# A change to a kernel

A Trainium2 kernel in raw Bass. Each change is traced through the code before it is run; then its result is given, and at the end why.

## The inputs

From the reference program:

~~~python
D_MODEL = 1024
BATCH = 1
SEQ = 1024
DEPTH = 2
SSM_WIDTH = D_MODEL // 2
SSM_GROUP = 16
SSM_GROUPS = SSM_WIDTH // SSM_GROUP
SSM_STATE = 64
DT_MIN = 1e-3
DT_MAX = 1e-1
N_HEADS = 8
QK_NOPE = 64
QK_ROPE = 32
QK_DIM = QK_NOPE + QK_ROPE
V_DIM = 64
Q_LORA = 256
KV_LORA = 128
ROPE_BASE = 10000.0
Q_BLOCK = 128
D_FF = -(-8 * D_MODEL // (3 * 256)) * 256
N_MOD = 6
EPS = 1e-6
IN_SIZES = (SSM_WIDTH, Q_LORA, KV_LORA, QK_ROPE, D_MODEL, D_MODEL)
IN_COLS = SSM_WIDTH + Q_LORA + KV_LORA + QK_ROPE + 2 * D_MODEL
kernel_name = "hybrid_s5_mla_adaln_trunk"
~~~

The reference program's inputs, by name, type and shape:

~~~text
x: float32 [1, 1024, 1024]
c: float32 [1, 1024]
positions: int32 [1, 1024]
w_ada: float32 [2, 1024, 6144]
b_ada: float32 [2, 6144]
norm1_g: float32 [2, 1024]
w_in: float32 [2, 1024, 2976]
ssm_a_re: float32 [2, 32, 64]
ssm_a_im: float32 [2, 32, 64]
ssm_log_dt: float32 [2, 32]
ssm_b_re: float32 [2, 32, 64, 16]
ssm_b_im: float32 [2, 32, 64, 16]
ssm_c_re: float32 [2, 32, 16, 64]
ssm_c_im: float32 [2, 32, 16, 64]
ssm_d: float32 [2, 512]
w_glu: float32 [2, 512, 512]
b_glu: float32 [2, 512]
w_a_out: float32 [2, 512, 1024]
q_norm_g: float32 [2, 256]
w_uq: float32 [2, 256, 768]
kv_norm_g: float32 [2, 128]
w_uk: float32 [2, 128, 512]
w_uv: float32 [2, 128, 512]
w_b_out: float32 [2, 512, 1024]
w_out: float32 [2, 1024, 1024]
norm2_g: float32 [2, 1024]
w_gate: float32 [2, 1024, 2816]
w_up: float32 [2, 1024, 2816]
w_down: float32 [2, 2816, 1024]
final_g: float32 [1024]
~~~

## The kernel

This version passes the check below. Parts that the changes do not touch are left out, as marked.

~~~python
from contextlib import ExitStack
import math
import numpy as np
import concourse.bass as bass
from concourse import mybir
from concourse.alu_op_type import AluOpType as ALU
ACT = mybir.ActivationFunctionType
F32 = mybir.dt.float32
F32R = mybir.dt.float32r
BF16 = mybir.dt.bfloat16
I32 = mybir.dt.int32
P = 128
# ... lines 13 to 27 left out
    def __init__(self, sem, per_layer, before=0):
        self.sem, self.per_layer, self.before = sem, per_layer, before
    def at(self, l, n):
        return l * self.per_layer + (n + self.before)
# ... lines 32 to 67 left out
def trunk(nc, x, c, positions, pos_q, row_consts, state_space, rope_const, w_ada, w_in, w_glu, w_a_out, w_uq, w_uk, w_uv,
# ... lines 69 to 71 left out
    KT = D // P
    TT = SEQ // P
    HALF = SEQ // 2
# ... lines 75 to 81 left out
    FT = w_gate.shape[2] // P
# ... lines 83 to 93 left out
    U_GLU = 32
    U_MERGE = 34
    U_OUT = 42
# ... lines 97 to 112 stand in the diff
    u_dram = nc.dram_tensor("u_scratch", (G, M, CH, NC), F32, kind="Internal").ap()
    y_dram = nc.dram_tensor("y_scratch", (G, M, CH, NC), F32, kind="Internal").ap()
    mask_dram = nc.dram_tensor("mask_scratch", (P, TT, SEQ), BF16, kind="Internal").ap()
# ... lines 116 to 119 left out
    with ctx:
# ... lines 121 to 137 left out
        mod = sb("mod", [P, 6, KT])
# ... lines 139 to 152 left out
        whi = sb("whi", [P, 2, 1024], F32R)
        wlo = sb("wlo", [P, 2, 1024], F32R)
# ... lines 155 to 265 left out
        blocks = sb("blocks", [P, 8, HALF])
# ... lines 267 to 278 left out
        hid_hi, hid_lo = (hid_hi_even, hid_hi_odd), (hid_lo_even, hid_lo_odd)
        place(0)
        e1_hi = sb("e1_hi", [P, 4, HALF], F32R)
# ... lines 282 to 287 left out
        e3_hi = sb("e3_hi", [P, 4, HALF], F32R)
# ... lines 289 to 306 left out
        half = sb("half", [P, SEQ])
# ... lines 308 to 312 left out
        ps = ctx.enter_context(nc.psum_tensor("ps", [P, 8, 512], F32))
# ... lines 314 to 316 left out
        def count(name, per_layer, before=0, credit=0):
            counter = Count(ctx.enter_context(nc.semaphore(name)), per_layer, before + credit)
            if credit:
                credits.append((counter, credit))
            return counter
# ... lines 322 to 421 left out
        glu_mul = count("glu_mul", 4, credit=1)
# ... lines 423 to 425 left out
        mg_free = count("mg_free", KT, credit=2)
# ... lines 427 to 430 left out
        wo_ev = count("wo_ev", KT + 2, credit=2)
        blocks_loaded = [count(f"block{s}_loaded", 16 * LAST) if s not in (0, 6) else
                         count(f"block{s}_loaded", 16 * FT) for s in (0, 1, 2, 3, 6, 7)]
        blocks_loaded[4:4] = (None, None)
# ... lines 435 to 442 stand in the diff
        e_hi = count("e_hi", 16)
# ... lines 444 to 450 stand in the diff
        hid_ready = count("hid_ready", 2 * FT)
        dn_mm = count("dn_mm", 6 * (LAST - 1) + 14)
        dn_ev = count("dn_ev", KT * (LAST + 1), credit=KT)
# ... lines 454 to 485 left out
        KR = kr_pieces()
        def block_number(f, name):
            if f == 1:
# ... lines 489 to 500 stand in the diff
        def block_view(tile, s, j=None):
            view = tile[:, s // 2, (s % 2) * HALF:(s % 2 + 1) * HALF]
            return view if j is None else view[:, j * P:(j + 1) * P]
        def block_hi_part(act, l, f, name, i=0):
            s, r = block_slot(f, name), RAW_SLOT[name]
# ... lines 506 to 512 stand in the diff
                act.wait_ge(slot_used[s].sem, slot_used[s].at(l, block_free(f, name)) + SLOT_STEP[s] * i)
            act.activation(block_view(whi, s), blocks[:, r, :], ACT.Copy).then_inc(block_hi.sem, 1)
        def block_lo_part(pool, l, f, name, i=0):
            s, r = block_slot(f, name), RAW_SLOT[name]
# ... lines 517 to 527 stand in the diff
                last = act.activation(dst(whi[:, s, :]), src(raw[:, s, :]), ACT.Copy)
            last.then_inc(w_hi_done.sem, 1)
        def split_lo(pool, l, n, q=0, pieces=PLAIN):
            s = n % 2
            pool.wait_ge(w_hi_done.sem, w_hi_done.at(l, n + 1) + 2 * q)
            for dst, src in pieces:
                last = pool.tensor_tensor(dst(wlo[:, s, :]), src(raw[:, s, :]), dst(whi[:, s, :].bitcast(F32)),
                                          ALU.subtract)
# ... lines 536 to 543 left out
        def products(pe, outs, w_h, w_l, xs, first, last):
            for o, (x_h, _) in zip(outs, xs):
                pe.matmul(o, w_h, x_h, start=first, stop=False)
            for o, (_, x_l) in zip(outs, xs):
                pe.matmul(o, w_h, x_l, start=False, stop=False)
            return [pe.matmul(o, w_l, x_h, start=False, stop=last) for o, (x_h, _) in zip(outs, xs)]
# ... lines 550 to 588 left out
        def half_cols(t):
            return slice(t * HALF, (t + 1) * HALF)
        def tile_products(pe, s, bank, hi, lo, kts, n_cols=P, col=0, first=True, last=True):
# ... lines 592 to 594 left out
            for wk, xk in kts:
                end = products(pe, [ps[:, bank, :], ps[:, bank + 1, :]], view_h[:, wk, col:col + P],
# ... lines 597 to 798 left out
                        rows = bass.ds((tile - 1 + name.endswith("END")) * P, P)
# ... lines 800 to 872 left out
        def _(pool):
# ... lines 874 to 886 left out
            for l in range(DEPTH):
# ... lines 888 to 1007 left out
                def e_lo_part(m, j):
                    wait(pool, e_hi, l, 4 * (m - 1) + j + 1)
                    value, hi, lo = ((t_late[:, j, :], e2_hi[:, j, :], e2_lo[:, j, :]),
                                     (t_late[:, 4 + j, :], e3_hi[:, j, :], e3_lo[:, j, :]),
                                     (t_low[:, j, :], h_hi[:, j, half_cols(1)], h_lo[:, j, half_cols(1)]))[m - 2]
                    pool.tensor_tensor(lo, value, hi.bitcast(F32), ALU.subtract).then_inc(e_ready.sem, 1)
# ... lines 1014 to 1020 stand in the diff
                for j in range(3):
                    e_lo_part(2, j)
                block_lo_part(pool, l, 1, "DN1")
                e_lo_part(2, 3)
# ... lines 1025 to 1041 stand in the diff
                    if k == 4 and l + 1 < DEPTH:
                        split_lo(pool, l + 1, U_U)
                    add_squares(l + 1, 0, 1, k)
        @block.tensor
        def _(pe):
            pe.wait_ge(pool_const.sem, 2)
            def mean_squares(l, o):
                occ, half = divmod(o, 2)
                wait(pe, sq_added[half], l, (KT - 1) * (occ + 1))
                for t in range(4 * half, 4 * half + 4):
                    last = pe.matmul(ps[:, 6, t:t + 1], sq_sum[:, t * P:(t + 1) * P], mean_col[:, :],
                                     start=True, stop=True)
                last.then_inc(sq_mm.sem, 1)
            def norm_scale(l, o):
                half = o % 2
                wait(pe, rstd_ready, l, o + 1)
                for t in range(4):
                    last = pe.matmul(ps[:, 4 + half, t * P:(t + 1) * P],
                                     rstd[:, 0, 4 * half + t:4 * half + t + 1].broadcast_to([P, P]), ident[:, 0:P],
                                     start=True, stop=True)
                last.then_inc(rb_mm.sem, 1)
            for half in range(2):
                if half:
                    wait(pe, std_ready, 0, 1)
                for k in range(KT):
                    pe.wait_ge(sq_ready[half].sem, k + 1)
                    for t in range(4):
# ... lines 1069 to 1071 left out
                        if t == 2 and k == KT - 1:
                            last.then_inc(sq_added[half].sem, 1)
                    if k == KT - 1:
                        last.then_inc(sq_mm.sem, 1)
                    elif k:
                        last.then_inc(sq_added[half].sem, 1)
                    if half and k == 3:
                        norm_scale(0, 0)
            for l in range(DEPTH):
                def u_products(k, steps):
# ... lines 1082 to 1084 left out
                    for ct, t in steps:
                        bank = U_BANK[ct][t]
                        if k == 0 and bank < 4:
                            wait(pe, dn_ev, l, bank - 3)
# ... lines 1089 to 1144 left out
                def s5_part(h):
                    b, part = divmod(h - S5_LAG[l], 4)
                    if 0 <= b < 8 and part != 2:
                        (batch_transposes, batch_states, None, batch_outputs)[part](b)
                def half_unit(u, b, half):
                    end = tile_products(pe, u % 2, b, h_hi, h_lo, [(k, k) for k in range(4 * half, 4 * half + 4)],
# ... lines 1151 to 1197 left out
                def queries(kind, i, t, bank):
# ... lines 1199 to 1201 left out
                    for k in range(2):
                        end = products(pe, [ps[:, bank, :]], w_h[:, k * P:(k + 1) * P], w_l[:, k * P:(k + 1) * P],
# ... lines 1204 to 1298 left out
                for a in range(2):
                    unit_ready(pe, l, U_GLU + a)
                    for kts in (Y_ORDER[:2], Y_ORDER[2:]) if a == 0 else (Y_ORDER,):
                        if a == 0:
                            wait(pe, y_ready, l, 2 if kts[0] == 0 else 4)
                        for nn in range(2):
                            if 2 * a + nn == 3:
                                wait(pe, o_sum, l, 4 * PAIRS)
                            for k in kts:
                                end = glu_products(a, nn, k)
                            if kts[-1] == Y_ORDER[-1]:
                                end[1].then_inc((glu_mm, unit_used)[nn].sem, 1)
                for t in range(KT):
# ... lines 1312 to 1320 left out
                    for k in range(4):
                        if t == 0:
                            wait(pe, yg_ready, l, k + 1)
                        end = tile_products(pe, j, 4 * j, yg_hi, yg_lo, [(k, k)], first=(k == 0), last=(k == 3))
                    end[1].then_inc(unit_used.sem, 1)
                for n in range(KT - 2):
                    unit_ready(pe, l, U_OUT + n)
                    wait(pe, wo_ev, l, n - 1)
                    for k in range(KT):
                        if n == 0:
                            wait(pe, mg_ready, l, KT if k == KT - 1 else KT - 1)
                        end = tile_products(pe, n % 2, 2 * (n % 2), mg_hi, mg_lo, [(k, k)],
                                            first=(k == 0), last=(k == KT - 1))
                    end[1].then_inc(unit_used.sem, 1)
# ... lines 1335 to 1357 left out
                def block_ready(f, name, i):
                    pe.wait_ge(block_lo.sem, block_lo.at(l, block_number(f, name) + 1) + 18 * i)
                def block_product(f, name, i, banks):
                    block_ready(f, name, i)
                    s, bank = block_slot(f, name), ps[:, banks + BANK[name], :]
                    opens, added = name in ("A11", "S1", "S2", "S3"), name in ("A12", "A22", "S4")
                    for j, (x_h, x_l) in enumerate(FACTORS[name]):
                        w_h, w_l = block_view(whi, s, j), block_view(wlo, s, j)
                        pe.matmul(bank, w_h, x_h, start=opens and j == 0, stop=False, skip_group_check=added)
                        pe.matmul(bank, w_h, x_l, start=False, stop=False, skip_group_check=added)
                        end = pe.matmul(bank, w_l, x_h, start=False, stop=(j == 3), skip_group_check=added)
                    end.then_inc(slot_used[s].sem, 1)
                def down_tiles(f, i, banks, tiles):
                    side = (f - 1) % 2
                    for d in tiles:
                        if d == 0:
                            pe.wait_ge(hid_ready.sem, hid_ready.at(l, 2 * f) + 4 * i)
                        if d % 4 == 0:
                            block_ready(f, "DN1" if d else "DN0", i)
                        s = block_slot(f, "DN1" if d >= 4 else "DN0")
                        if d >= 2:
                            pe.wait_ge(dn_ev.sem, dn_ev.at(l, KT * (f - 1) + d - 1) + 2 * KT * i)
                        b = banks + 2 * (d % 2)
                        end = products(pe, [ps[:, b, :], ps[:, b + 1, :]], block_view(whi, s, d % 4),
                                       block_view(wlo, s, d % 4),
                                       [(hid_hi[side][:, half_cols(t)], hid_lo[side][:, half_cols(t)]) for t in range(2)],
                                       True, True)
                        end[1].then_inc((slot_used[s] if d % 4 == 3 else dn_mm).sem, 1)
                def ffn_unit(f, i=0):
                    up_banks, down_banks = 4 * (f % 2), 4 - 4 * (f % 2)
                    pe.wait_ge(dn_ev.sem, dn_ev.at(l, KT * (f - 2) + 7) + 2 * KT * i)
                    block_product(f, "A11", i, up_banks)
                    if f == 2:
                        wait(pe, e1_ready, l, 4)
                    pe.wait_ge(dn_ev.sem, dn_ev.at(l, KT * (f - 1)) + 2 * KT * i)
# ... lines 1393 to 1402 stand in the diff
                    down_tiles(f, i, down_banks, (4, 5))
                    if f == 2:
                        wait(pe, e_ready, l, 12)
                    pe.wait_ge(c_sum.sem, c_sum.at(l, 5 * (f - 2) + 2) + 10 * i)
                    block_product(f, "A22", i, up_banks)
                    down_tiles(f, i, down_banks, (6, 7))
                    pe.wait_ge(c_sum.sem, c_sum.at(l, 5 * (f - 2) + 3) + 10 * i)
                    block_product(f, "S4", i, up_banks)
                def plain_part(name, t):
                    if t == 0:
                        block_ready(1, name, 0)
                    s, k = PLAIN_SLOT[name], 4 * (name in ("A12", "A22"))
                    bank = ps[:, 4 + t + 2 * (name in ("A21", "A22")), :]
                    for j in range(4):
                        w_h, w_l, cols_ = block_view(whi, s, j), block_view(wlo, s, j), half_cols(t)
                        pe.matmul(bank, w_h, h_hi[:, k + j, cols_], start=k + j == 0, stop=False)
                        pe.matmul(bank, w_h, h_lo[:, k + j, cols_], start=False, stop=False)
                        end = pe.matmul(bank, w_l, h_hi[:, k + j, cols_], start=False, stop=k + j == KT - 1)
                    if name == "A22":
                        end.then_inc(slot_used[3].sem, 1)
                    elif t:
                        end.then_inc(slot_used[s].sem, 3 if name == "A21" else 1)
                def plain_unit():
                    for name in ("A11", "A12"):
                        for t in range(2):
                            plain_part(name, t)
                    down_tiles(1, 0, 0, (0, 1))
                    plain_part("A21", 0)
                    down_tiles(1, 0, 0, (2, 3))
                    plain_part("A21", 1)
                    down_tiles(1, 0, 0, (4, 5))
# ... lines 1434 to 1484 stand in the diff
                            unit_ready(pe, l, U_FFN + w_i)
                        wait(pe, h_ready, l, KT * (2 + t) + k + 1)
                        last = tile_half(pe, w_i, 2 * w_i + t, t, h_hi, h_lo, k, k == 0, k == KT - 1)
                        if t and k == 3:
                            last.then_inc(slot_used[2 * w_i].sem, 1)
# ... lines 1490 to 1494 left out
                mean_squares(l, 3)
# ... lines 1496 to 1526 left out
        def _(act):
# ... lines 1528 to 1534 left out
            def square(l, occ, t, k, tile=None):
                wait(act, sq_added[t], l, (KT - 1) * occ + (max(k - 2, 1) if k >= 2 else 0))
                act.activation(sq_ring[:, 2 * t + k % 2, :], x_sb[:, k if tile is None else tile, half_cols(t)], ACT.Square)\
                    .then_inc(sq_ready[t].sem, 1)
            def norm_std(l, o):
                t = 4 * (o % 2)
                wait(act, sq_mm, l, o + 1)
                act.activation(std[:, 0, t:t + 4], ps[:, 6, t:t + 4], ACT.Sqrt, bias=eps_col[:, :])\
                    .then_inc(std_ready.sem, 1)
# ... lines 1544 to 1578 left out
            for l in range(DEPTH):
# ... lines 1580 to 1635 left out
                def s5_part(h):
                    b, part = divmod(h - S5_LAG[l], 4)
# ... lines 1638 to 1804 left out
                for part, tiles in enumerate((slice(0, 2), slice(2, KT))):
                    act.dma_start(x_sb[:, tiles, :], xs_dram[:, tiles, :]).then_inc(x_back[part].sem, 16)
                for n in range(KT - 2):
                    split_hi(act, l, U_OUT + n + 2)
                    wait(act, wo_ev, l, n + 1)
                    if n == 0:
                        for part in x_back:
                            wait(act, part, l, 16)
# ... lines 1813 to 1835 left out
                def e_hi_part(m, j):
# ... lines 1837 to 1842 left out
                    elif j == 0:
                        wait(act, slot_used[2], l, 4)
# ... lines 1845 to 1847 left out
                def first_silu(t):
# ... lines 1849 to 1851 left out
                    act.activation(s_half[:, t, :], ps[:, t, :], ACT.Silu).then_inc(silu_done.sem, 1)
                def plain_silu(t):
                    if t == 0:
                        wait(act, slot_used[1], l, 1)
                    wait(act, hid_ready, l, t + 1)
                    act.activation(s_half[:, t, :], ps[:, 4 + t, :], ACT.Silu).then_inc(silu_done.sem, 1)
                def hid_hi_part(f, t, i=0):
                    act.wait_ge(hid_mul.sem, hid_mul.at(l, 2 * f + t + 1) + 4 * i)
                    if t == 0 and f >= 2:
                        act.wait_ge(slot_used[3].sem, slot_used[3].at(l, 2 * f - 2) + 4 * i)
                    elif t == 0 and f == 1:
                        wait(act, e_ready, l, 12)
                    copy(hid_hi[f % 2][:, half_cols(t)], s_half[:, t, :]).then_inc(hid_hi_done.sem, 1)
                def gate_silu(f, i, up_banks):
                    act.wait_ge(slot_used[2].sem, slot_used[2].at(l, 3 * f - 1) + 6 * i)
# ... lines 1867 to 1873 stand in the diff
                    act.wait_ge(c_sum.sem, c_sum.at(l, 5 * (f - 2)) + 10 * i)
                    copy(c_part[:, 0, :], ps[:, up_banks, :]).then_inc(p1_copied.sem, 1)
                def ffn_unit(f, i=0):
                    up_banks = 4 * (f % 2)
                    p1_copy(f, i, up_banks)
# ... lines 1879 to 1890 stand in the diff
                for k in range(KT):
                    hidden_hi(l, 3, k)
                    if k == 4:
                        block_hi_part(act, l, 1, "A11")
                for name in ("A21", "A12"):
                    block_hi_part(act, l, 1, name)
                for t in range(2):
                    first_silu(t)
                block_hi_part(act, l, 1, "A22")
                for j in range(4):
                    e_hi_part(1, j)
                for t in range(2):
                    hid_hi_part(0, t)
                block_hi_part(act, l, 1, "DN0")
                for j in range(3):
                    e_hi_part(2, j)
                block_hi_part(act, l, 1, "DN1")
# ... lines 1908 to 1910 left out
                for t in range(2):
                    plain_silu(t)
# ... lines 1913 to 1921 stand in the diff
                with act.Fori(0, (LAST - 3) // 2) as i:
                    for f in (2, 3):
# ... lines 1924 to 1948 stand in the diff
                norm_rows(l + 1, 0)
                for k in range(3):
                    if l + 1 < DEPTH:
                        hidden_hi(l + 1, 0, k)
                    last_square(1, 5 + k)
                if l + 1 < DEPTH:
                    split_hi(act, l + 1, U_U + 1)
            norm_std(DEPTH, 1)
            norm_rows(DEPTH, 1)
        @block.vector
        def _(dve):
            def lo_of(out, value, hi):
                return dve.tensor_tensor(out, value, hi.bitcast(F32), ALU.subtract)
# ... lines 1962 to 1971 left out
            def ada_product(l, n, m, rows=ada_raw, factors=c_bc):
# ... lines 1973 to 1975 left out
                row_products(mod[:, m, k:k + 1], rows[:, k % 2, :], factors[:, :]).then_inc(ada_used.sem, 1)
            def modulation(l, n, m, bias):
                wait(dve, ada_used, l, KT * (n + 1))
                apart(dve)
                dve.tensor_tensor(mod[:, m, :], mod[:, m, :], bias, ALU.add).then_inc(mod_ready.sem, 1)
# ... lines 1981 to 2055 left out
            def hidden_scaled(l, o, k):
                cols_, n = half_cols(o % 2), h_number(o, k)
# ... lines 2058 to 2063 left out
            def hidden_lo(l, o, k):
                cols_, n = half_cols(o % 2), h_number(o, k)
# ... lines 2066 to 2077 left out
            for l in range(DEPTH):
# ... lines 2079 to 2216 left out
                t0, t1, t2 = (z_tmp[:, t, :, :] for t in range(3))
# ... lines 2218 to 2277 left out
                def head_sum(M):
                    i, m = divmod(M, 4)
                    rows, cols_ = slice(64 * (m // 2), 64 * (m // 2) + 64), half_cols(m % 2)
# ... lines 2281 to 2381 left out
                                dve.wait_ge(block_lo.sem, block_lo.at(l, block_number(f - 1, "S1") + 1) + 18 * i)
# ... lines 2383 to 2387 left out
                                dve.wait_ge(block_lo.sem, block_lo.at(l, block_number(f - 1, "S4") + 1) + 18 * i)
# ... lines 2389 to 2395 left out
                            dve.wait_ge(block_lo.sem, block_lo.at(l, block_number(f, "S2") + 1) + 18 * i)
                            sum_ = dve.tensor_tensor(s2, a12, s2, ALU.subtract)
                        sum_.then_inc(block_sum.sem, 1)
                def last_out(n, t):
                    x_tile = x_sb[:, n, half_cols(t)]
# ... lines 2401 to 2409 left out
                dve.tensor_tensor(sh_step[:, :], mod[:, 3, 4:KT], mod[:, 3, 0:4], ALU.subtract).then_inc(sh_ready.sem, 1)
# ... lines 2411 to 2427 left out
                def upper_sums(j):
# ... lines 2429 to 2431 left out
                    dve.scalar_tensor_tensor(t22, t22, shift, t_low[:, j, :], ALU.add, ALU.subtract).then_inc(e_sum.sem, 1)
# ... lines 2433 to 2435 left out
                def hid_product(f, t, factor, i=0):
                    dve.wait_ge(silu_done.sem, silu_done.at(l, 2 * f + t + 1) + 4 * i)
                    dve.tensor_tensor(s_half[:, t, :], s_half[:, t, :], factor, ALU.mult).then_inc(hid_mul.sem, 1)
                def hid_lo_part(f, t, i=0):
                    dve.wait_ge(hid_hi_done.sem, hid_hi_done.at(l, 2 * f + t + 1) + 4 * i)
                    lo_of(hid_lo[f % 2][:, half_cols(t)], s_half[:, t, :], hid_hi[f % 2][:, half_cols(t)])\
                        .then_inc(hid_ready.sem, 1)
                def down_part(f, banks, tiles, i=0):
                    for d in tiles:
                        if d % 4 < 3:
                            dve.wait_ge(dn_mm.sem, dn_mm.at(l, 6 * (f - 1) + d - d // 4 + 1) + 12 * i)
                        elif f == 1:
                            s = PLAIN_SLOT["DN1" if d == 7 else "DN0"]
                            dve.wait_ge(slot_used[s].sem, slot_used[s].at(l, 3 - s))
                        else:
                            dve.wait_ge(slot_used[3].sem, slot_used[3].at(l, 2 * (f - 1) + d // 4 + 1) + 4 * i)
                        dve.wait_ge(dn_ev.sem, dn_ev.at(l, KT * (f - 2) + d + 1) + 2 * KT * i)
                        dve.scalar_tensor_tensor(x_sb[:, d, :], pair(banks + 2 * (d % 2)), mod[:, 5, d:d + 1], x_sb[:, d, :],
                                                 ALU.mult, ALU.add).then_inc(dn_ev.sem, 1)
                t1, t3, u21 = (c_part[:, n, :] for n in range(3))
                def summed(f, n, i):
                    dve.wait_ge(c_sum.sem, c_sum.at(l, 5 * (f - 2) + n) + 10 * i)
                def sum_b(f, i, up_banks):
                    dve.wait_ge(slot_used[2].sem, slot_used[2].at(l, 3 * f) + 6 * i)
                    dve.tensor_tensor(t1, t1, ps[:, up_banks + 1, :], ALU.add).then_inc(c_sum.sem, 1)
                def sum_c_d(f, i, up_banks):
                    dve.wait_ge(slot_used[0].sem, slot_used[0].at(l, 2 * f + 1) + 4 * i)
                    summed(f, 1, i)
                    dve.tensor_tensor(t3, t1, ps[:, up_banks + 2, :], ALU.add).then_inc(c_sum.sem, 1)
                    summed(f, 2, i)
                    dve.tensor_tensor(t3, t3, ps[:, up_banks + 3, :], ALU.add).then_inc(c_sum.sem, 1)
# ... lines 2467 to 2485 stand in the diff
                    block_sums(f + 1, SUMS[2:3], i)
                    up_first(f, i, up_banks)
                    down_part(f, down_banks, (6, 7), i)
                    hid_lo_part(f, 0, i)
                    gate_second(f, i, up_banks)
                    hid_product(f, 1, t3, i)
# ... lines 2492 to 2498 left out
                def first_low(j):
                    wait(dve, e_hi, l, j + 1)
                    lo_of(e1_lo[:, j, :], t_low[:, j, :], e1_hi[:, j, :]).then_inc(e1_ready.sem, 1)
# ... lines 2502 to 2504 left out
                    hid_lo_part(0, t)
                wait(dve, sh_ready, l, 1)
                wait(dve, e1_sum, l, 4)
# ... lines 2508 to 2518 stand in the diff
                hid_lo_part(1, 0)
                wait(dve, slot_used[3], l, 2)
                hid_product(1, 1, ps[:, 7, :])
                hid_lo_part(1, 1)
                apart(dve)
                with dve.Fori(0, (LAST - 3) // 2) as i:
                    for f in (2, 3):
# ... lines 2526 to 2532 stand in the diff
                        wait(dve, dn_mm, l, 6 * (LAST - 1) + n + 1 - (n > 11))
# ... lines 2534 to 2556 stand in the diff
                    hidden_scaled(l + 1, 0, 0)
                last_down(1, 5)
                if l + 1 < DEPTH:
                    hidden_lo(l + 1, 0, 0)
                last_down(1, 6)
                if l + 1 < DEPTH:
                    hidden_lo(l + 1, 0, 1)
                last_down(1, 7)
            def result(t, k):
                cols_ = half_cols(t)
                dve.scalar_tensor_tensor(fin[:, k, cols_], x_sb[:, k, cols_], cols[:, 0, ROW_FG + k:ROW_FG + k + 1],
                                         rb[:, cols_], ALU.mult, ALU.mult).then_inc(fin_t.sem, 1)
# ... lines 2569 to 2602 left out
~~~

## The check

Each version is built for the chip and then run in the instruction-level simulator with its race detector on. The run must end, and the outputs must be finite and agree with the reference within bounds. A version can fail by a data race, a semaphore race, a deadlock, NaN or inf, wrong values, a read of memory that it has not written, or a refusal by the build. The simulator fills memory that was never written with NaN and refuses most reads of bytes that still belong to an earlier tile. The race detector takes semaphore waits and drains, with what follows from them, as order. Queue order serves between TensorE's matmuls and transposes, except in the row-tile case below; on another engine it does not order a compute instruction's write after an earlier compute instruction's read, whatever the distance. It also counts as data races, when nothing orders them, two engines on one PSUM bank and 32-partition quadrant, reads included; two matmuls from different row tiles of one tiling mode into one bank and quadrant; and two Pool instructions in which different Q7 cores both read or both write the same 16 partitions, the cores being counted from each operand's start partition. A wait on an engine's compute instruction covers its earlier compute instructions. Most reads of SBUF or PSUM bytes last written under another tensor's name are refused, padding included.

## Change 1, to the kernel above

~~~diff
--- before.py
+++ after.py
@@ -97,16 +97,16 @@
     U_FFN = 50
     UNITS = U_FFN + 2
     LAST = FT - 1
-    BLOCKS = ("A11", "S1", "A12", "DN0", "S3", "A22", "S2", "DN1", "S4")
+    BLOCKS = ("A11", "S1", "A12", "DN0", "S3", "A22", "S2", "S4", "DN1")
     PLAIN_BLOCKS = ("A11", "A21", "A12", "A22", "DN0", "DN1")
-    LAST_BLOCKS = BLOCKS[:7] + ("DN0_END", "S4", "DN1", "DN1_END")
+    LAST_BLOCKS = ("A11", "S1", "A12", "S3", "A22", "DN0", "S2", "DN0_END", "DN1", "S4", "DN1_END")
     W_SLOT = {"A11": 0, "S3": 0, "S1": 1, "A22": 1, "A12": 2, "S2": 2, "S4": 2, "DN0": 3, "DN1": 3}
     PLAIN_SLOT = {"A11": 0, "A12": 1, "A21": 2, "A22": 3, "DN0": 0, "DN1": 1}
-    LAST_SLOT = W_SLOT | {"S4": 0, "DN0_END": 2, "DN1": 1, "DN1_END": 0}
+    TAIL_PLACE = {"DN0": 0, "DN1": 1, "DN0_END": 2, "DN1_END": 3}
+    TAIL_BANK = ((0, 1, 2, 3, 4, 5, 0, 1), (2, 3, 5, 7, 0, 1, 2, 3))
     RAW_SLOT = {"A11": 0, "A12": 1, "A21": 2, "S3": 2, "A22": 3, "S1": 4, "S2": 5, "S4": 5, "DN0": 6, "DN1": 7,
                 "DN0_END": 6, "DN1_END": 0}
     SUMS = ("S1", "S3", "S2", "S4")
-    TAIL_ORDER = (4, 5, 6, 7, 0, 1, 2, 3)
     assert UNITS % 2 == 0
     xs_dram = nc.dram_tensor("xs_scratch", (P, KT, SEQ), F32, kind="Internal").ap()
     gate_dram = nc.dram_tensor("gate_scratch", (2 * KT, P, SEQ), F32, kind="Internal").ap()
@@ -435,8 +435,8 @@
         block_sum = count("block_sum", 4 * (LAST - 1))
         block_hi = count("block_hi", 9 * LAST - 1)
         block_lo = count("block_lo", 9 * LAST - 1)
-        slot_used = [count("slot0_used", 2 * LAST + 2), count("slot1_used", 2 * LAST),
-                     count("slot2_used", 3 * LAST), count("slot3_used", 2 * (LAST - 1), credit=1)]
+        slot_used = [count("slot0_used", 2 * LAST + 1), count("slot1_used", 2 * LAST),
+                     count("slot2_used", 3 * LAST + 1), count("slot3_used", 2 * (LAST - 1), credit=1)]
         tail_used = count("tail_used", 2)
         e1_sum = count("e1_sum", 4)
         e_sum = count("e_sum", 12)
@@ -444,7 +444,7 @@
         e1_ready = count("e1_ready", 4)
         e_ready = count("e_ready", 12)
         p1_copied = count("p1_copied", LAST - 1)
-        c_sum = count("c_sum", 5 * (LAST - 1), credit=5)
+        c_sum = count("c_sum", 5 * (LAST - 1) + 1, credit=5)
         silu_done = count("silu_done", 2 * FT)
         hid_mul = count("hid_mul", 2 * FT)
         hid_hi_done = count("hid_hi_done", 2 * FT)
@@ -489,12 +489,10 @@
                 return PLAIN_BLOCKS.index(name)
             return 9 * (f - 1) - 3 + (LAST_BLOCKS if f == LAST else BLOCKS).index(name)
         def block_slot(f, name):
-            return {1: PLAIN_SLOT, LAST: LAST_SLOT}.get(f, W_SLOT)[name]
+            return (PLAIN_SLOT if f == 1 else W_SLOT)[name]
         def block_free(f, name):
             if f == 1:
                 return {"A11": 1, "A21": 1, "DN0": 2, "DN1": 1}[name]
-            if f == LAST and name in ("S4", "DN0_END", "DN1", "DN1_END"):
-                return {"S4": 2 * f + 1, "DN0_END": 3 * f, "DN1": 2 * f, "DN1_END": 2 * f + 2}[name]
             return {"A11": 2 * f - 1, "S1": 2 * f - 2, "A12": 3 * f - 2, "DN0": 2 * f - 2, "S3": 2 * f, "A22": 2 * f - 1,
                     "S2": 3 * f - 1, "DN1": 2 * f - 1, "S4": 3 * f}[name]
         SLOT_STEP = (4, 4, 6, 4)
@@ -506,7 +504,7 @@
             if name in SUMS:
                 act.wait_ge(block_sum.sem, block_sum.at(l, 4 * (f - 2) + SUMS.index(name) + 1) + 8 * i)
             else:
-                act.wait_ge(blocks_loaded[r].sem, blocks_loaded[r].at(l, 16 * (f + (name in ("DN0_END", "DN1_END")))) + 32 * i)
+                act.wait_ge(blocks_loaded[r].sem, blocks_loaded[r].at(l, 16 * f) + 32 * i)
             if f == 1 and name in ("A12", "A22"):
                 act.wait_ge(unit_used.sem, unit_used.at(l, U_FFN + 1 + (name == "A22")))
             else:
@@ -517,11 +515,24 @@
             pool.wait_ge(block_hi.sem, block_hi.at(l, block_number(f, name) + 1) + 18 * i)
             pool.tensor_tensor(block_view(wlo, s), blocks[:, r, :], block_view(whi, s).bitcast(F32), ALU.subtract)\
                 .then_inc(block_lo.sem, 1)
+        def tail_hi_part(act, l, name):
+            r, j = RAW_SLOT[name], TAIL_PLACE[name]
+            act.wait_ge(blocks_loaded[r].sem, blocks_loaded[r].at(l, 16 * (LAST + name.endswith("END"))))
+            act.wait_ge(slot_used[1].sem, slot_used[1].at(l, 2 * LAST - 1))
+            act.activation(e1_hi[:, j, :], blocks[:, r, :], ACT.Copy).then_inc(block_hi.sem, 1)
+        def tail_lo_part(pool, l, name):
+            r, j = RAW_SLOT[name], TAIL_PLACE[name]
+            pool.wait_ge(block_hi.sem, block_hi.at(l, block_number(LAST, name) + 1))
+            pool.wait_ge(slot_used[0].sem, slot_used[0].at(l, 2 * LAST + 1))
+            pool.tensor_tensor(e3_hi[:, j, :], blocks[:, r, :], e1_hi[:, j, :].bitcast(F32), ALU.subtract)\
+                .then_inc(block_lo.sem, 1)
         def split_hi(act, l, n, q=0, pieces=PLAIN):
             s = n % 2
             act.wait_ge(raw_loaded[s].sem, raw_loaded[s].at(l, 32 * (n // 2 + 1)) + 32 * q)
-            if l and n < 2:
-                act.wait_ge(tail_used.sem, tail_used.at(l, n - 1))
+            if l and n == 0:
+                act.wait_ge(slot_used[1].sem, slot_used[1].at(l - 1, 2 * LAST))
+            elif l and n == 1:
+                act.wait_ge(slot_used[2].sem, slot_used[2].at(l - 1, 3 * LAST + 1))
             elif l or n:
                 act.wait_ge(unit_used.sem, unit_used.at(l, n - 1) + 2 * q)
             for dst, src in pieces:
@@ -1014,7 +1025,7 @@
                 def unit_lows(f, i=0):
                     for name in BLOCKS[4:]:
                         block_lo_part(pool, l, f, name, i)
-                    for name in BLOCKS[:4]:
+                    for name in BLOCKS[:3 if f == LAST - 1 else 4]:
                         block_lo_part(pool, l, f + 1, name, i)
                 for name in PLAIN_BLOCKS[:5]:
                     block_lo_part(pool, l, 1, name)
@@ -1025,17 +1036,23 @@
                 for j in range(4):
                     e_lo_part(3, j)
                 block_lo_part(pool, l, 2, "A11")
-                for j in range(4):
+                for j in range(2):
                     e_lo_part(4, j)
-                for name in BLOCKS[1:4]:
+                block_lo_part(pool, l, 2, "S1")
+                for j in range(2, 4):
+                    e_lo_part(4, j)
+                for name in ("A12", "DN0"):
                     block_lo_part(pool, l, 2, name)
                 apart(pool)
                 with pool.Fori(0, (LAST - 3) // 2) as i:
                     for f in (2, 3):
                         unit_lows(f, i)
                 unit_lows(LAST - 1)
-                for name in LAST_BLOCKS[4:]:
-                    block_lo_part(pool, l, LAST, name)
+                for name in LAST_BLOCKS[3:]:
+                    if name in TAIL_PLACE:
+                        tail_lo_part(pool, l, name)
+                    else:
+                        block_lo_part(pool, l, LAST, name)
                 for k in range(1, KT):
                     add_squares(l + 1, 0, 0, k)
                 for k in range(1, KT if l + 1 < DEPTH else KT - 1):
@@ -1393,10 +1410,11 @@
                     block_product(f, "S1", i, up_banks)
                     pe.wait_ge(p1_copied.sem, p1_copied.at(l, f - 1) + 2 * i)
                     block_product(f, "A12", i, up_banks)
-                    down_tiles(f, i, down_banks, range(4))
+                    down_tiles(f, i, down_banks, (0, 1))
                     if f == 2:
                         wait(pe, e_ready, l, 4)
                     block_product(f, "S2", i, up_banks)
+                    down_tiles(f, i, down_banks, (2, 3))
                     if f == 2:
                         wait(pe, e_ready, l, 8)
                     block_product(f, "S3", i, up_banks)
@@ -1434,51 +1452,67 @@
                     plain_part("A22", 0)
                     down_tiles(1, 0, 0, (6, 7))
                     plain_part("A22", 1)
-                def tail_products(half, n, d, part):
-                    name = f"DN{d // 4}" + ("", "_END")[part]
-                    s, hid = LAST_SLOT[name], 1 - LAST % 2 if part == 0 else LAST % 2
-                    return products(pe, [ps[:, n % 4, :]], block_view(whi, s, d % 4), block_view(wlo, s, d % 4),
-                                    [(hid_hi[hid][:, half_cols(half)], hid_lo[hid][:, half_cols(half)])],
-                                    part == 0, part == 1)[0]
+                def tail_products(half, d, part):
+                    j, hid = TAIL_PLACE[f"DN{d // 4}" + ("", "_END")[part]], 1 - LAST % 2 if part == 0 else LAST % 2
+                    cols_ = slice((d % 4) * P, (d % 4 + 1) * P)
+                    end = products(pe, [ps[:, TAIL_BANK[half][d], :]], e1_hi[:, j, cols_], e3_hi[:, j, cols_],
+                                   [(hid_hi[hid][:, half_cols(half)], hid_lo[hid][:, half_cols(half)])],
+                                   part == 0, part == 1)[0]
+                    if part:
+                        end.then_inc((tail_used if half and d % 4 == 3 else dn_mm).sem, 1)
+                def bank_evicted(n):
+                    pe.wait_ge(dn_ev.sem, dn_ev.at(l, KT * (LAST - 1) + n + 1))
                 def last_unit():
+                    sums = 5 * (LAST - 2)
                     pe.wait_ge(dn_ev.sem, dn_ev.at(l, KT * (LAST - 2) + 7))
                     block_product(LAST, "A11", 0, 4)
                     pe.wait_ge(dn_ev.sem, dn_ev.at(l, KT * (LAST - 1)))
                     block_product(LAST, "S1", 0, 4)
                     pe.wait_ge(p1_copied.sem, p1_copied.at(l, LAST - 1))
                     block_product(LAST, "A12", 0, 4)
+                    block_product(LAST, "S3", 0, 4)
                     block_product(LAST, "S2", 0, 4)
-                    block_product(LAST, "S3", 0, 4)
+                    pe.wait_ge(c_sum.sem, c_sum.at(l, sums + 1))
+                    block_product(LAST, "A22", 0, 4)
                     pe.wait_ge(hid_ready.sem, hid_ready.at(l, 2 * LAST))
                     block_ready(LAST, "DN0", 0)
-                    for d in range(3):
-                        tail_products(0, d, d, 0)
-                    pe.wait_ge(c_sum.sem, c_sum.at(l, 5 * (LAST - 2) + 2))
-                    block_product(LAST, "A22", 0, 4)
-                    tail_products(0, 3, 3, 0)
-                    pe.wait_ge(c_sum.sem, c_sum.at(l, 5 * (LAST - 2) + 3))
-                    block_product(LAST, "S4", 0, 4)
+                    for d in range(4):
+                        tail_products(0, d, 0)
+                    block_ready(LAST, "DN1", 0)
+                    pe.wait_ge(silu_done.sem, silu_done.at(l, 2 * LAST + 1))
+                    tail_products(0, 4, 0)
+                    pe.wait_ge(c_sum.sem, c_sum.at(l, sums + 4))
+                    tail_products(0, 5, 0)
                     pe.wait_ge(hid_ready.sem, hid_ready.at(l, 2 * LAST + 1))
                     block_ready(LAST, "DN0_END", 0)
                     for d in range(4):
-                        tail_products(0, d, d, 1).then_inc(dn_mm.sem, 1)
-                    for half in range(2):
-                        if half:
-                            pe.wait_ge(hid_ready.sem, hid_ready.at(l, 2 * LAST + 2))
-                        for t in range(KT if half else 4):
-                            n, d = (8 + t, TAIL_ORDER[t]) if half else (4 + t, 4 + t)
-                            pe.wait_ge(dn_ev.sem, dn_ev.at(l, KT * (LAST - 1) + n - 3))
-                            if n == 4:
-                                block_ready(LAST, "DN1", 0)
-                            tail_products(half, n, d, 0)
-                            if n == 4:
-                                block_ready(LAST, "DN1_END", 0)
-                            end = tail_products(half, n, d, 1)
-                            end.then_inc((tail_used if half and t % 4 == 3 else dn_mm).sem, 1)
-                            if half and t == 2:
-                                mean_squares(l + 1, 0)
-                            if half and t == 4:
-                                norm_scale(l + 1, 0)
+                        tail_products(0, d, 1)
+                    block_ready(LAST, "DN1_END", 0)
+                    for d in (4, 5):
+                        tail_products(0, d, 1)
+                    for d in (6, 7):
+                        bank_evicted(d - 6)
+                        for part in range(2):
+                            tail_products(0, d, part)
+                    pe.wait_ge(c_sum.sem, c_sum.at(l, sums + 2))
+                    block_product(LAST, "S4", 0, 4)
+                    for d, before in enumerate((2, 3, 5, None, 6, 7)):
+                        if before is None:
+                            pe.wait_ge(c_sum.sem, c_sum.at(l, sums + 6))
+                        else:
+                            bank_evicted(before)
+                        tail_products(1, d, 0)
+                    mean_squares(l + 1, 0)
+                    pe.wait_ge(hid_ready.sem, hid_ready.at(l, 2 * LAST + 2))
+                    for d in range(3):
+                        tail_products(1, d, 1)
+                    norm_scale(l + 1, 0)
+                    for d in range(3, 6):
+                        tail_products(1, d, 1)
+                    for d in (6, 7):
+                        bank_evicted(d + 2)
+                        for part in range(2):
+                            tail_products(1, d, part)
                 def first_up(w_i, t, ks):
                     for k in ks:
                         if k == 0 and t == 0:
@@ -1867,7 +1901,7 @@
                     act.wait_ge(hid_ready.sem, hid_ready.at(l, 2 * f - 1) + 4 * i)
                     act.activation(s_half[:, 0, :], ps[:, up_banks, :], ACT.Silu).then_inc(silu_done.sem, 1)
                 def second_silu(f, i):
-                    act.wait_ge(c_sum.sem, c_sum.at(l, 5 * (f - 1)) + 10 * i)
+                    act.wait_ge(c_sum.sem, c_sum.at(l, 5 * (f - 1) + (f == LAST)) + 10 * i)
                     act.activation(s_half[:, 1, :], s_half[:, 1, :], ACT.Silu).then_inc(silu_done.sem, 1)
                 def p1_copy(f, i, up_banks):
                     act.wait_ge(slot_used[0].sem, slot_used[0].at(l, 2 * f) + 4 * i)
@@ -1879,12 +1913,12 @@
                     for name in ("S3", "A22", "S2"):
                         block_hi_part(act, l, f, name, i)
                     gate_silu(f, i, up_banks)
-                    for name in ("DN1", "S4"):
+                    for name in ("S4", "DN1"):
                         block_hi_part(act, l, f, name, i)
                     for name in ("A11", "S1"):
                         block_hi_part(act, l, f + 1, name, i)
                     hid_hi_part(f, 0, i)
-                    for name in ("A12", "DN0"):
+                    for name in ("A12", "DN0")[:1 if f == LAST - 1 else 2]:
                         block_hi_part(act, l, f + 1, name, i)
                     second_silu(f, i)
                     hid_hi_part(f, 1, i)
@@ -1913,9 +1947,9 @@
                 block_hi_part(act, l, 2, "A11")
                 for j in range(4):
                     e_hi_part(4, j)
+                block_hi_part(act, l, 2, "S1")
                 hid_hi_part(1, 0)
-                for name in ("S1", "A12"):
-                    block_hi_part(act, l, 2, name)
+                block_hi_part(act, l, 2, "A12")
                 hid_hi_part(1, 1)
                 block_hi_part(act, l, 2, "DN0")
                 apart(act)
@@ -1924,25 +1958,29 @@
                         ffn_unit(f, i)
                 ffn_unit(LAST - 1)
                 p1_copy(LAST, 0, 4)
-                for name in ("S3", "A22", "S2"):
+                for name in ("S3", "A22"):
                     block_hi_part(act, l, LAST, name)
+                tail_hi_part(act, l, "DN0")
+                block_hi_part(act, l, LAST, "S2")
                 gate_silu(LAST, 0, 4)
-                for name in ("DN0_END", "S4", "DN1"):
-                    block_hi_part(act, l, LAST, name)
+                for name in ("DN0_END", "DN1"):
+                    tail_hi_part(act, l, name)
+                block_hi_part(act, l, LAST, "S4")
+                tail_hi_part(act, l, "DN1_END")
                 hid_hi_part(LAST, 0)
-                block_hi_part(act, l, LAST, "DN1_END")
-                second_silu(LAST, 0)
-                hid_hi_part(LAST, 1)
                 def last_square(t, k):
                     wait(act, dn_ev, l, KT * (LAST - 1 + t) + k + 1)
-                    square(l + 1, 0, t, k, TAIL_ORDER[k] if t else k)
+                    square(l + 1, 0, t, k)
+                for k in range(6):
+                    last_square(0, k)
+                second_silu(LAST, 0)
+                last_square(0, 6)
+                hid_hi_part(LAST, 1)
+                last_square(0, 7)
                 table(ACT.Sqrt)
-                for k in range(KT):
-                    last_square(0, k)
-                for k in range(3):
+                norm_std(l + 1, 0)
+                for k in range(4):
                     last_square(1, k)
-                norm_std(l + 1, 0)
-                last_square(1, 3)
                 if l + 1 < DEPTH:
                     split_hi(act, l + 1, U_U)
                 last_square(1, 4)
@@ -2467,19 +2505,17 @@
                 def up_first(f, i, up_banks):
                     dve.wait_ge(slot_used[1].sem, slot_used[1].at(l, 2 * f) + 4 * i)
                     dve.tensor_tensor(u21, t1, ps[:, up_banks + 2, :], ALU.add).then_inc(c_sum.sem, 1)
-                    summed(f, 4, i)
+                    summed(f, 4 + (f == LAST), i)
                     hid_product(f, 0, u21, i)
                 def gate_second(f, i, up_banks):
-                    if f == LAST:
-                        dve.wait_ge(slot_used[0].sem, slot_used[0].at(l, 2 * f + 2))
-                    else:
-                        dve.wait_ge(slot_used[2].sem, slot_used[2].at(l, 3 * f + 1) + 6 * i)
+                    dve.wait_ge(slot_used[2].sem, slot_used[2].at(l, 3 * f + 1) + 6 * i)
                     dve.tensor_tensor(s_half[:, 1, :], t1, ps[:, up_banks + 3, :], ALU.add).then_inc(c_sum.sem, 1)
                 def ffn_unit(f, i=0):
                     up_banks, down_banks = 4 * (f % 2), 4 - 4 * (f % 2)
-                    down_part(f, down_banks, range(4), i)
+                    down_part(f, down_banks, (0, 1), i)
                     block_sums(f, ("S4",), i)
                     sum_b(f, i, up_banks)
+                    down_part(f, down_banks, (2, 3), i)
                     block_sums(f + 1, SUMS[:2], i)
                     sum_c_d(f, i, up_banks)
                     down_part(f, down_banks, (4, 5), i)
@@ -2508,11 +2544,10 @@
                 for j in range(2):
                     upper_sums(j)
                 for j in range(2):
-                    down_part(1, 0, (j,))
+                    down_part(1, 0, (2 * j, 2 * j + 1))
                     upper_sums(2 + j)
-                down_part(1, 0, (2, 3))
+                down_part(1, 0, (4, 5))
                 block_sums(2, SUMS[:3])
-                down_part(1, 0, (4, 5))
                 wait(dve, slot_used[3], l, 1)
                 hid_product(1, 0, ps[:, 6, :])
                 down_part(1, 0, (6, 7))
@@ -2526,7 +2561,7 @@
                         ffn_unit(f, i)
                 ffn_unit(LAST - 1)
                 def last_down(t, k):
-                    n, d = 8 * t + k, TAIL_ORDER[k] if t else k
+                    n, d = 8 * t + k, k
                     if t and k % 4 == 3:
                         wait(dve, tail_used, l, k // 4 + 1)
                     else:
@@ -2534,23 +2569,30 @@
                     if t == 0:
                         wait(dve, dn_ev, l, KT * (LAST - 2) + d + 1)
                     x_tile = x_sb[:, d, half_cols(t)]
-                    dve.scalar_tensor_tensor(x_tile, ps[:, n % 4, :], mod[:, 5, d:d + 1], x_tile, ALU.mult, ALU.add)\
+                    dve.scalar_tensor_tensor(x_tile, ps[:, TAIL_BANK[t][k], :], mod[:, 5, d:d + 1], x_tile, ALU.mult, ALU.add)\
                         .then_inc(dn_ev.sem, 1)
                 block_sums(LAST, ("S4",))
-                sum_b(LAST, 0, 4)
-                sum_c_d(LAST, 0, 4)
+                dve.wait_ge(slot_used[0].sem, slot_used[0].at(l, 2 * LAST + 1))
+                dve.tensor_tensor(t3, t1, ps[:, 6, :], ALU.add).then_inc(c_sum.sem, 1)
+                summed(LAST, 1, 0)
+                dve.tensor_tensor(t3, t3, ps[:, 7, :], ALU.add).then_inc(c_sum.sem, 1)
+                dve.wait_ge(slot_used[2].sem, slot_used[2].at(l, 3 * LAST))
+                summed(LAST, 2, 0)
+                dve.tensor_tensor(t3, t3, ps[:, 5, :], ALU.add).then_inc(c_sum.sem, 1)
+                dve.tensor_tensor(t1, t1, ps[:, 5, :], ALU.add).then_inc(c_sum.sem, 1)
+                summed(LAST, 4, 0)
                 up_first(LAST, 0, 4)
                 hid_lo_part(LAST, 0)
+                for k in range(KT):
+                    last_down(0, k)
                 gate_second(LAST, 0, 4)
-                last_down(0, 0)
                 hid_product(LAST, 1, t3)
-                last_down(0, 1)
                 hid_lo_part(LAST, 1)
-                for k in range(2, KT):
-                    last_down(0, k)
-                for k in range(4):
+                for k in range(2):
                     last_down(1, k)
                 norm_inverse(l + 1, 0)
+                for k in range(2, 4):
+                    last_down(1, k)
                 last_down(1, 4)
                 if l + 1 < DEPTH:
                     wait(dve, a1_ready, l + 1, 0)
~~~

### Trace

1. Hunks in order.
 - Constants: `BLOCKS` swaps S4 and DN1; `LAST_BLOCKS` is reordered; `TAIL_PLACE` and `TAIL_BANK` replace `LAST_SLOT` and `TAIL_ORDER`.
 - Counts: slot0 2L+1, slot2 3L+1, c_sum one more per layer.
 - `block_slot`, `block_free` and the load wait lose their last-unit cases.
 - `tail_hi_part` writes `e1_hi`; `tail_lo_part` writes `e3_hi`; `split_hi` waits on slots 1 and 2.
 - Pool: `unit_lows` and the layer-start and tail orders change.
 - PE: down tiles are split around S2; `last_unit` is rewritten over banks 0-7.
 - ACT: S4 precedes DN1, S1 of f=2 moves ahead of `hid_hi_part(1, 0)`, and tail squares interleave.
 - DVE: down parts are re-spaced and the last unit's sums and evictions are reordered.

2. Sizes. `D_FF` is 11*256 = 2816, so FT=22 and LAST=21. The last unit has `up_banks` 4 and LAST-1=20 uses banks 0-3. The Fori runs 9 trips, f=2..19; f=20 follows.

3. Slot totals.
 - Slot 0: first-up 1, plain A11 1, DN0 1, then A11 and S3 for 20 units: 43 = 2*21+1.
 - Slot 1: A12, DN1, then S1 and A22: 42.
 - Slot 2: first-up 1, A21 3, then 60: 64 = 3*21+1.
 - Slot 3: plain A22 increments for both t, 2, plus DN0 and DN1 for f=2..20, 38: 40. The credit is outside `at`'s n.

4. Block order. At f=2 numbers start at 6. ACT issues A11, S1, A12, DN0, then S3, A22, S2, S4, DN1; Pool matches through `BLOCKS`. For unit 21 ACT gives A11, S1, A12 (from f=20 with `[:1]`), then S3, A22, DN0, S2, DN0_END, DN1, S4, DN1_END. `LAST_BLOCKS` and Pool's `[3:]` agree. The last number is 177+10=187, so 188 increments, equal to 9*21-1.

5. Does the new layer start deadlock? S1 hi of f=2 needs slot 1 at 2, which is tile 7 of f=1. Tile 7 waits `dn_ev` 6, given by `down_part(1, 0, (4, 5))`, which precedes `block_sums` on DVE. DN1 hi comes after e_hi_part(2, 0..2), and those sums need only tiles 0 and 1 evicted. `upper_sums(3)` waits for tile 3, which needs DN0 and A21's first half only. Pool's S1 lo sits after e_lo(4,1), and ACT issues S1 hi before the `e_ready` 12 wait. No printed cycle exists; the inner waits of `upper_sums` are left out.

6. Steady unit, f=10. PE: A11, S1, A12, tiles 0-1, S2, 2-3, S3, 4-5, A22, 6-7, S4. S4 hi waits slot 2 at 30, which is S2's product. DN1 hi then waits slot 3 at 19, which is tile 3. DVE evicts 0-1, forms S4, does `sum_b` after S2, then evicts 2-3. Tile 4 waits `dn_ev` for d=2, given after `sum_b`. Tile 7 needs d=5 evicted, before `block_sums(f + 1, SUMS[2:3])`. Next S1 hi needs A22, whose c_sum wait of 2 is met by `sum_c_d`. The chain advances.

7. Are `e1_hi` and `e3_hi` free when overwritten? S1 of 21 is the last e1 product and brings slot 1 to 41, the value `tail_hi_part` waits for. S3 of 21 brings slot 0 to 43, the value `tail_lo_part` waits for. `e_lo_part(3)` names `e3_hi` with `e_ready` 8, the count S3 waited for. `FACTORS` is left out, but the `e1_ready` wait before S1 and the `e_ready` 8 wait before S3 fit this. The tail reads the same names it wrote; each [P,512] block fits one j. PE's `block_ready` on the lo covers the hi, since Pool waited for it.

8. Tail supply: DN0's lo needs S3 product; S3 and A22 lows precede it on Pool, and PE issues S3 before needing S2. S4 hi needs S2's product and DVE's S4 sum, which needs S2 lo. DN1_END hi precedes `hid_hi_part(LAST, 0)` and needs its load and slot 1 at 41, which ACT has already waited for at DN0. The loader is not printed.

9. c_sum for unit 21 starts at 95: t3 from bank 6 (96), bank 7 (97), bank 5 (98), t1 from bank 5 (99), u21 (100), gate second (101). The total is 101 = 5*20+1. A22 into bank 6 waits 96; S4 into bank 7 waits 97; tail bank 5 waits 99. `second_silu` waits 100+1.
 Arithmetic: t3 = p1+S3+S1+S2 and t1 = p1+S2, the same sums as before.

10. Does moving S3 ahead of S2 expose t3? DVE's own read of t3 in `hid_product(20, 1)` raised hid_mul 42; ACT's `hid_hi_part(20, 1)` waited for it, and DVE's `hid_lo_part(20, 1)` waited for hid_hi_done 42. The read is ordered before the new t3 write. Reading t1 follows `p1_copied`, which PE waited for before A12 and S3. The later t1 write follows its earlier read because `summed(LAST, 2, 0)` covers it; 99 is waited before u21.

11. Banks, half 0: tiles 0-3 use banks 0-3 after `hid_ready` 42, so all reads by unit 20 are over. Tile 4 in bank 4 waits silu_done 43, the read of bank 4. Tiles 6 and 7 reuse banks 0 and 1 after evictions 0 and 1.
 Half 1: banks 2, 3, 5 wait evictions 2, 3, 5; bank 7 waits c_sum 101; banks 0, 1 wait 6, 7; tiles 6, 7 return to 2, 3 after evictions 8, 9. Open groups never share a bank, so one start does not clear another's written bits, which the Trainium skill's PSUM page describes per bank and quadrant.

12. Norm banks: mean_squares uses bank 6, last read at c_sum 100, covered by 101. norm_scale uses bank 4, evicted at n=4, covered by the wait for n=5. The next layer's `wait(pe, dn_ev, l, bank - 3)` gives n=12..15 for banks 0..3, matching tiles 4-7. Banks 5 and 7 (n=10, 11) have no such wait. Is a race open there? `hidden_lo(l + 1, 0, 0)` follows `last_down(1, 5)` on DVE, so the lows that u products read come after both evictions; the wait itself is left out.

13. Eviction counts: dn_mm takes 8 in half 0 and 6 in half 1, 14 in all; n=12 asks for 12 after `- (n > 11)`, its ordinal. tail_used gets d=3 and d=7. DVE and PE both go in natural tile order.

14. Tail deadlock? DVE evicts all of half 0 before gate_second; PE needs only those evictions before S4. ACT's six squares precede second_silu and need only evictions and Pool additions after DN1_END lo. mean_squares needs square 7, which follows `hid_hi_part(LAST, 1)`, itself fed by S4; S4 precedes mean_squares on PE. norm_inverse comes after tiles 0-1 of half 1, and PE issues those before norm_scale. PE tile 6 needs eviction 8, already made.

15. `split_hi` in the next layer: unit 0 covers slots 0 and 1; A22 of 21 is later than S3 on PE, so slot 1 at 42 frees both. Unit 1 covers slots 2 and 3; S4 at 64 is later than every DN1. The lows follow `w_hi_done`. Tail weights no longer live in `whi`.

16. Remaining risk: `e1_hi` and `e3_hi` stay live to the end of the layer, and the overlays after `place(0)` with their next-layer writers are left out; so are the loader's waits and the placement of `sq_ring`. No printed line shows a conflict. The riskiest new access is Pool's write of `e3_hi`, closed by `slot_used[0].at(l, 2 * LAST + 1)`. The forecast is a pass, with the overlay as the main doubt.

Verdict before the run: it passes the check (chance of passing: 75 in 100).

### Result

The version passed the check. It also gave the right result on a Trainium2 chip.

## Why change 1 passed

A near version failed with a data race:

~~~text
RaceCondition: Single-core race (core 0)
READ(c_part_142) without proper synchronization with prior op WRITE(c_part_142) which is DVE instruction #1325, but this READ is only synchronized with DVE instructions through #1323.
Prior Instruction I-19162 : DVE TensorTensor out=[dt.float32@c_part_142_set:[[1536, 128], [1, 512]]] in=[dt.float32@c_part_142_set:[[1536, 128], [1, 512]], dt.float32@ps_set+2560:[[4096, 128], [1, 512]]] op=AluOpType.add  update:S[c_sum]++1
[cut]
~~~

From that version to this one:

~~~diff
--- before.py
+++ after.py
@@ -2506,5 +2506,5 @@
                     dve.wait_ge(slot_used[1].sem, slot_used[1].at(l, 2 * f) + 4 * i)
                     dve.tensor_tensor(u21, t1, ps[:, up_banks + 2, :], ALU.add).then_inc(c_sum.sem, 1)
-                    summed(f, 4, i)
+                    summed(f, 4 + (f == LAST), i)
                     hid_product(f, 0, u21, i)
                 def gate_second(f, i, up_banks):
@@ -2581,4 +2581,5 @@
                 dve.tensor_tensor(t3, t3, ps[:, 5, :], ALU.add).then_inc(c_sum.sem, 1)
                 dve.tensor_tensor(t1, t1, ps[:, 5, :], ALU.add).then_inc(c_sum.sem, 1)
+                summed(LAST, 4, 0)
                 up_first(LAST, 0, 4)
                 hid_lo_part(LAST, 0)
~~~

The tightest place is the vector engine's reordered sums in the last unit. From base 95, `c_sum` reaches 96 and 97 for t3 with banks 6 and 7, 98 for t3 with bank 5, 99 for t1 with bank 5, 100 for `u21` and 101 for the second gate. `summed(LAST, 4, 0)` waits for 99 before `up_first` reads t1. `summed(f, 4 + (f == LAST), i)` then waits for 100 before `hid_product(f, 0, u21, i)` reads `u21`.

The near version lacked the first wait. Its message names the `c_part` write #1325 with input `ps_set+2560`, which is bank 5 (5 × 512), and says the read is ordered only through #1323. That fits `summed(LAST, 2, 0)`, count 97, as the last wait. The reader is not named; likely it is the `u21` addition in `up_first`. The kernel before the change was protected by `summed(f, 1, i)` in `sum_c_d`, after `sum_b` had written t1. With the old count of 4 in `up_first`, the `u21` read would be covered only to 99; that wait alone was not run.

The deciding rule comes from the task's race rules and the message: a read after a write on this engine needs a wait or an explicit drain. The Trainium skill's VectorE page agrees: its DRAIN does not make a same-engine read-after-write safe.

The trace in hindsight. Step 10 decided it: "99 is waited before u21" closes the pair the near version broke. Step 9 lists `u21` at 100, but no step tests its own read in `hid_product`, which the changed wait in `up_first` covers. Steps 5, 7, 8, 12 and 16 rested partly on lines left out: the inner waits of `upper_sums`, `FACTORS`, the loader, the wait of `hidden_lo`, and the overlays. The pass settles these doubts for the simulator; the stated correct chip run shows a right result there.

To carry over. When sums on the vector engine are reordered or one is added to a shared counter, recount each later wait against the exact write whose result it guards, including the consumer of the intermediate sum.
